# A change to a kernel

A Trainium2 kernel in raw Bass. Each change is traced through the code before it is run; then its result is given, and at the end why.

## The inputs

From the reference program:

~~~python
D_MODEL = 1024
BATCH = 1
SEQ = 256
DEPTH = 1
N_META = 16
NORM_EPS = 1e-6
HG_HEADS = 8
HG_DK = D_MODEL // HG_HEADS
HG_DV = D_MODEL // HG_HEADS
HG_WIDTH = HG_HEADS * HG_DK
HG_CHUNK = 16
MLA_HEADS = 8
QK_NOPE = 128
QK_ROPE = 64
V_HEAD = 128
Q_LORA = 256
KV_LORA = 256
ROPE_THETA = 10000.0
ATTN_BLOCK = 128
FFN_HIDDEN = ((8 * D_MODEL + 3 * 256 - 1) // (3 * 256)) * 256
IN_SIZES = (HG_WIDTH, HG_WIDTH, HG_WIDTH, HG_WIDTH,
            Q_LORA, KV_LORA, QK_ROPE,
            D_MODEL, D_MODEL)
IN_COLS = sum(IN_SIZES)
DEPTH_2 = 2
D_MIX = D_MODEL
D_CONV = D_MIX // 2
CONV_WIDTH = 31
N_HEADS = 8
HEAD_DIM = 64
D_ATTN = N_HEADS * HEAD_DIM
N_IDX_HEADS = 8
IDX_DIM = 64
TOPK_MAX = 256
Q_BLOCK = 64
POS_BLOCK = 128
LN_EPS = 1e-5
IDX_SCALE = IDX_DIM ** -0.5
IDX_W_SCALE = N_IDX_HEADS ** -0.5
DEEPNORM_ALPHA = (2.0 * DEPTH_2) ** 0.25
DEEPNORM_BETA = (8.0 * DEPTH_2) ** -0.25
D_IN = sum(IN_SIZES_2)
_drawn_inputs = setup_inputs
def setup_inputs(seed=0):
    out = dict(first_inputs(seed))
    for name, value in second_inputs(seed + 1).items():
        if name != "x":
            out[name + "_2"] = value
    return out
def setup_inputs(seed=0):
    import zlib
    import numpy as np
    out = dict(_drawn_inputs(seed))
    spreads = {}
    factors = {'b_gate': 6.228,
     'lb_logits': 2.87,
     'q_a_norm_g': 4.014,
     'kv_a_norm_g': 3.595,
     'ffn_post_g': 2.691,
     'conv_b_2': 8.0,
     'conv_ln_g_2': 8.0,
     'conv_ln_b_2': 8.0,
     'post_ln_g_2': 3.706,
     'post_ln_b_2': 4.009}
    for name, (base, spread) in spreads.items():
        noise = np.random.default_rng([zlib.crc32(name.encode()), seed]).standard_normal(out[name].shape)
        drawn = base * np.exp(spread * noise) if base else spread * noise
        out[name] = __import__('jax').numpy.asarray(drawn.astype(out[name].dtype))
    for name, factor in factors.items():
        out[name] = (out[name] * factor).astype(out[name].dtype)
    return out
~~~

## The kernel

This version passes the check below. Parts that the changes do not touch are left out, as marked.

~~~python
from contextlib import ExitStack
import numpy as np
import concourse.bass as bass
from concourse import mybir
F32 = mybir.dt.float32
F32R = mybir.dt.float32r
U32 = mybir.dt.uint32
ALU = mybir.AluOpType
ACT = mybir.ActivationFunctionType
P = 128
META = 16
SEQ = 256
L = META + SEQ
D = 1024
DC = D // P
HEADS = 8
EPS_RMS = 1e-6
EPS_LN = 1e-5
NEG = -3.0e38
# ... lines 20 to 32 left out
HD = 64
TOPK = min(256, L // 4)
ROUNDS = -(-TOPK // 8)
IDX_SCALE = float(HD) ** -0.5
# ... lines 37 to 41 left out
CONST = {}
# ... lines 43 to 48 left out
def shape_constants():
    c = np.zeros((P, N_CONST), np.float32)
    def put(name, a):
        at, n = CONST[name]
# ... lines 53 to 71 left out
    for name, first, rows in (("causal_m", 0, META), ("causal_0", META, P), ("causal_1", META + P, P)):
# ... lines 73 to 76 left out
VEC_LIST = [("mix_pre_g", 8), ("mix_post_g", 8), ("ffn_pre_g", 8), ("ffn_post_g", 8), ("b_gate", 16),
# ... lines 78 to 126 left out
def part(name, c):
    return f"{name}{c // 2}", c % 2
# ... lines 129 to 134 left out
TAPS_AT_GATE = {1: 18, 2: 23}
# ... lines 136 to 141 left out
ORDER = [(n, i) for n, k in (("c0", 2), ("c1", 2), ("kpe", 1)) for i in range(k)]
# ... lines 143 to 168 left out
CHUNK = {c: i for i, c in enumerate(ORDER)}
# ... lines 170 to 179 left out
BANK = [_g % 2 for _g in range(len(ORDER))]
# ... lines 181 to 183 left out
PS_AT = [0] * len(ORDER)
# ... lines 185 to 206 left out
def bass_blocks(nc, a, out):
    ctx = ExitStack()
    with ctx:
        def sb(name, shape, dt=F32):
            return ctx.enter_context(nc.sbuf_tensor(name, shape, dt))
        sems = {}
        def sem(name):
            if name not in sems:
                sems[name] = ctx.enter_context(nc.semaphore(name))
            return sems[name]
# ... lines 217 to 249 left out
        PS = ctx.enter_context(nc.psum_tensor("PS", [P, 8, 512], F32))
        def cst(name, rows=P):
            at, n = CONST[name]
            return const[0:rows, at:at + n]
        ident, rotm, cosT, sinT = cst("ident"), cst("rot"), cst("cos"), cst("sin")
# ... lines 255 to 292 left out
        kiT, kir, qiT, qir = z(L), z(2, L), z(4, L), z(4, L)
# ... lines 294 to 297 left out
        k2r = z(HEADS, L)
        q2, k2 = z(4, L), z(4, L)
        assert z.at <= 10752, z.at
        z = Zone(zoneB)
        q2r = z(4, L)
# ... lines 303 to 305 left out
        relu = z(2, L)
        score = z(2, L)
        rope2_a = z(2, L)
        sel = z(2, L)
# ... lines 310 to 329 left out
        def piece_views(i):
            name, m = PIECES[i]
            width, row, col, rows, n = pieces(name)[m]
            src = slot(name)[:, row * width:(row + rows) * width].rearrange("p (k n) -> p k n", n=width)[:, :, col:col + n]
            return (src,) + tuple(w[:, i % PAIRS, 0:n * rows].rearrange("p (k n) -> p k n", n=n) for w in (w_hi, w_lo))
        def out_of_psum(eng, name, m=0):
            by, count = OUT[CHUNK[name, m]]
            eng.wait_ge(sem(by), count)
        def tap_weight(l, j, c):
            return cols[:, TAP_COL[l] + CC * j + c:TAP_COL[l] + CC * j + c + 1]
        Q_TILES = [(META, P, META + P), (META + P, P, L)]
# ... lines 341 to 345 left out
        CAUSAL = {0: "causal_m", META: "causal_0", META + P: "causal_1"}
        block = ctx.enter_context(nc.Block())
        @block.sync
        def _(sp):
# ... lines 350 to 352 left out
            def free(name):
                before = PREV[name]
                if before in MLA_USED:
                    sp.wait_ge(sem("chunk_done"), CHUNK[MLA_USED[before]] + 1)
                elif before is not None:
                    sp.wait_ge(sem("w_lo"), SPLIT[before, len(pieces(before)) - 1] + 1)
            def full(name, ins):
                ins.then_inc(sem(f"slot{SLOT[name]}_full"), 16)
# ... lines 361 to 374 left out
            def load_twice(name, w, n, cols_):
                free(name)
                dst = slot(name)[:, 0:DC * (n + 64)].rearrange("p (k n) -> p k n", k=DC)
# ... lines 378 to 413 left out
        def _(pe):
# ... lines 415 to 419 left out
            def done(ins):
                ins.then_inc(sem("chunk_done"), 1)
# ... lines 422 to 434 left out
            def chunk(name, m, x, t0=0, ready=None, free=None):
# ... lines 436 to 444 left out
                rows = hi_w.shape[2]
# ... lines 446 to 546 left out
            def rope(tag, i, src, bank):
                if i >= 2:
                    pe.wait_ge(sem(f"{tag}_roped"), i - 1)
                rows, n = src.shape
                mm(PS[0:rows, bank + i % 2, 0:n], rotm[0:rows, 0:rows], src, start=True, stop=True)\
                    .then_inc(sem(f"{tag}_rope"), 1)
# ... lines 553 to 565 left out
            def attention_step(i, tag, steps, s_mm, o_mm, p_buf, pt_buf, probs, lag, o_banks):
                n = len(steps)
                if i < n:
                    if i >= 2:
                        pe.wait_ge(sem(f"{tag}_masked"), i - 1)
                    s_mm(steps[i], PS[:, 2 + i % 2, :]).then_inc(sem(f"{tag}_scores"), 1)
                j = i - lag
                if 0 <= j < n:
                    h, q0, nq, nk = steps[j]
# ... lines 575 to 582 left out
                if 0 <= j < n:
                    h, q0, nq, nk = steps[j]
# ... lines 585 to 592 left out
            def mla_scores(step, b):
                h, q0, nq, nk = step
# ... lines 595 to 683 left out
            def ffo_chunk(c):
# ... lines 685 to 689 left out
                for q in range(4):
# ... lines 691 to 693 left out
                    for i in range(hi_w.shape[1]):
# ... lines 695 to 697 left out
                        last = three(PS[:, BANK[g], PS_AT[g]:PS_AT[g] + SEQ], hi_w[:, i, :], lo_w[:, i, :], hid_hi[:, k, :], hid_lo[:, k, :],
# ... lines 699 to 703 left out
            for l in range(DEPTH2):
                T = f"L{l}"
                q_from = 0 if l == 0 else META
                n_q = L - q_from
# ... lines 708 to 710 left out
                chunk(f"{T}kw", 0, X)
                for m in range(5):
                    chunk(*part(f"{T}qi", m) if m < 4 else part(f"{T}q", 0), X, q_from)
                    out_of_psum(pe, *part(f"{T}qi", m - 1) if m else (f"{T}kw", 0))
                    rope("i", 5 * l + m, qiT[:, m - 1, q_from:L] if m else kiT[0:HD, :], 4)
                    if m == 0:
                        g = CHUNK[f"{T}kw", 1]
                        bank_free(g)
                        for t in range(2):
                            last = nc.tensor.transpose(PS[:, BANK[g], 8 * t:8 * t + 8],
                                                       kiT[HD:HD + HEADS, META + t * P:META + (t + 1) * P],
                                                       ident[HD:HD + HEADS, HD:HD + HEADS])
                        done(last)
                chunk(*part(f"{T}q", 1), X, q_from)
                pe.wait_ge(sem("i_roped"), 5 * (l + 1))
                out_of_psum(pe, *part(f"{T}a", 0))
                pe.wait_ge(sem("ki_twin"), 16 * (l + 1))
                pe.wait_ge(sem("pads"), l + 1)
                for s in range(16):
                    t, h = divmod(s, HEADS)
# ... lines 731 to 736 stand in the diff
                        n, m = IDX_FILL[s // 2]
                        chunk(*part(f"{T}{n}", m), X, q_from if n == "q" else 0)
                for i, (n, m) in enumerate(ROPE_FILL):
                    chunk(*part(f"{T}{n}", m), X, 0 if n == "v" else q_from)
                    if i == 0:
                        pe.wait_ge(sem("score"), 16 * (l + 1))
                    out_of_psum(pe, *part(f"{T}{'q' if i < 4 else 'k'}", i % 4))
                    rope("q", 8 * l + i, q2[:, i, q_from:L] if i < 4 else k2[:, i - 4, :], 4)
                out_of_psum(pe, *part(f"{T}v", 3))
                for x, (t0, n) in enumerate(KEY_CHUNKS):
                    g = CHUNK[f"{T}vt", x]
                    bank_free(g)
                    for c in range(4):
                        last = nc.tensor.transpose(PS[0:n, BANK[g], c * P:(c + 1) * P], vT2[:, c, t0:t0 + n], ident)
                    done(last)
                def dsa_attention(i):
# ... lines 753 to 760 stand in the diff
                        else:
                            pe.wait_ge(sem("meta_q"), HEADS)
                            for h in range(HEADS):
                                last = mm(b, meta_q[:, h // 2, :], k2r[:, h, 0:META], start=(h == 0), stop=(h == HEADS - 1))
                        last.then_inc(sem(f"{A}_scores"), 1)
                    j = i - DSA_LAG
                    if 0 <= j < DSA_N[l]:
                        t, h, width, _, _ = dsa_step(j)
                        if j < DSA_TILES:
                            pe.wait_ge(sem(f"{A}_exp"), j + 1)
                        else:
                            pe.wait_ge(sem("meta_p"), 1)
                        if j >= 2:
                            pe.wait_ge(sem(f"{A}_pt_out"), j - 1)
                        p, b = at2_p[:, j % (DSA_LAG + 1), :], PS[:, 4 + j % 2, :]
                        if j < DSA_TILES:
                            for k0 in range(0, width, P):
                                last = nc.tensor.transpose(b[:, k0:k0 + P], p[:, k0:k0 + P], ident)
                        else:
                            last = nc.tensor.transpose(b[0:META, 0:P], p[:, 0:META], ident)
                        last.then_inc(sem(f"{A}_pt"), 1)
                    j = i - DSA_LAG - 1
                    if 0 <= j < DSA_TILES:
                        t, h, width, _, _ = dsa_step(j)
                        pe.wait_ge(sem(f"{A}_pt_out"), j + 1)
                        if j == HEADS:
                            pe.wait_ge(sem("att_o_out"), 2 * l + 1)
                        for k0 in range(0, width, P):
# ... lines 789 to 795 stand in the diff
                    dsa_attention(s)
                    if s == CLN_STEP[l]:
                        pe.wait_ge(sem("acc_out"), 2 * l + 2)
                        pe.wait_ge(sem("first_taps"), CC)
                        for c in range(CC):
                            last = mm(PS[:, 7, 0:n_q], mean_of(CONV_C), acc[:, c, q_from:L], start=(c == 0),
                                      stop=(c == CC - 1))
                        last.then_inc(sem(f"{T}cln_mean"), 1)
                    if s == CLN_STEP[l] + 3:
                        for c in range(CC):
                            pe.wait_ge(sem(f"sq_{T}cln"), c + 1)
                            last = mm(PS[:, 7, 0:n_q], mean_of(CONV_C), cln_sq[:, c, 0:n_q], start=(c == 0),
# ... lines 808 to 814 left out
                for c in range(4):
                    if l == 0:
                        for h in (2 * c, 2 * c + 1):
                            r = slice(h % 2 * HD, h % 2 * HD + HD)
                            mm(PS[r, TURN_BANKS[c], 0:META], v2[0:META, 0, h * HD:(h + 1) * HD],
# ... lines 820 to 837 left out
            for half in range(2):
                pe.wait_ge(sem("h_post"), DC * (DEPTH2 - 1) + 4 * half + 4)
                for t in range(2):
                    g = CHUNK["out", 2 * half + t]
                    bank_free(g)
                    for c in range(4):
                        last = nc.tensor.transpose(PS[:, BANK[g], c * P:(c + 1) * P],
# ... lines 845 to 847 left out
        def _(pool):
            sub = nc.gpsimd.tensor_tensor
            def lo_piece(i):
                src, hi_w, lo_w = piece_views(i)
# ... lines 852 to 855 left out
                sub(lo_w, src, hi_w, ALU.subtract).then_inc(sem("w_lo"), 1)
# ... lines 857 to 859 left out
            def lo_x(tag, c, dst, src, hi_):
                pool.wait_ge(sem(f"hi_{tag}"), c + 1)
                sub(dst, src, hi_, ALU.subtract).then_inc(sem(f"lo_{tag}"), 1)
            def first_taps(l, c):
# ... lines 864 to 871 left out
                sub(taps, windows, w.to_broadcast([P, META, TAPS]), ALU.mult).then_inc(sem("first_tap"), 1)
# ... lines 873 to 885 left out
            pool.wait_ge(sem("chunk_done"), CHUNK["start", DC + 1] + 1)
# ... lines 887 to 942 left out
        def _(act):
            af = nc.scalar.activation
            def take(name, m, dst, f=ACT.Copy, rows=P, c0=0, n=L, view=None, count=True, ahead=True, **kw):
                g = CHUNK[name, m]
                act.wait_ge(sem("chunk_done"), g + 1)
                src = PS[0:rows, BANK[g], PS_AT[g] + c0:PS_AT[g] + c0 + n]
                ins = af(dst, view(src) if view else src, f, **kw)
                if count:
                    ins.then_inc(sem("chunk_out"), 1)
                    if g in ENDS and ahead:
                        round_piece(ENDS[g] + PAIRS)
            def round_after(name, m):
                g = CHUNK[name, m]
                act.wait_ge(sem("chunk_done"), g + 1)
                round_piece(ENDS[g] + PAIRS)
            def round_piece(i):
                if i < len(PIECES):
                    src, hi_w, _ = piece_views(i)
                    w_ready(act, PIECES[i][0])
                    af(hi_w, src, ACT.Copy).then_inc(sem("w_hi"), 1)
# ... lines 963 to 965 left out
            def split(tag, c, dst, src, ready):
                act.wait_ge(*ready)
                af(dst, src, ACT.Copy).then_inc(sem(f"hi_{tag}"), 1)
            def squares(tag, c, src, wait, n, added=False):
# ... lines 970 to 972 left out
                af(sq[:, c % 2, 0:n], src, ACT.Square).then_inc(sem(f"sq_{tag}"), 1)
            def std(tag, sums, bank, eps, dst, guard=None):
# ... lines 975 to 978 left out
                af(dst, PS[:, bank, 0:dst.shape[1]], ACT.Sqrt, bias=eps).then_inc(sem(f"std_{tag}"), 1)
# ... lines 980 to 990 left out
            af(x_rs, x_sums, ACT.Sqrt, scale=1.0 / D, bias=eps_rms).then_inc(sem("x_std"), 1)
            act.wait_ge(sem("x_inv"), 1)
            for half in range(2):
                cols_ = slice(512 * half, 512 * half + 512)
                af(x_nrm[:, 0, cols_], x_tok[:, 0, cols_], ACT.Copy, scale=x_rs[:, 0:1]).then_inc(sem(f"x_nrm{half}"), 1)
            act.wait_ge(sem("cols_in"), 16)
            for c in range(DC):
                act.wait_ge(sem("x_turned"), c + 1)
                af(x_hi[:, c, :], PS[:, 4 + c % 4, 0:L], ACT.Copy, scale=vec("mix_pre_g", c)).then_inc(sem("hi_pre"), 1)
# ... lines 1000 to 1041 left out
            def attention_step(i, tag, steps, s_buf, p_buf, pt_buf, r_buf, o_of, lag, late):
                n = len(steps)
                def exp():
                    h, q0, nq, nk = steps[i]
                    act.wait_ge(sem(f"{tag}_masked"), i + 1)
# ... lines 1047 to 1054 left out
                if 0 <= j < n:
                    h, q0, nq, nk = steps[j]
# ... lines 1057 to 1060 left out
                    af(pt_buf[:, j % 2, 0:width], PS[:, 4 + j % 2, 0:width], ACT.Copy).then_inc(sem(f"{tag}_pt_out"), 1)
                j = i - lag - 1
                if 0 <= j < n:
                    h, q0, nq, nk = steps[j]
                    act.wait_ge(sem(f"{tag}_o"), j + 1)
                    dst = o_of(h, q0, nq)
# ... lines 1067 to 1070 left out
                    else:
                        af(dst, PS[:, 6 + j % 2, 0:nq], ACT.Copy).then_inc(sem(f"{tag}_o_out"), 1)
                if i < n and late:
                    exp()
                if i < n and not late:
                    h, q0, nq, nk = steps[i]
                    act.wait_ge(sem(f"{tag}_inv"), i + 1)
                    af(p_buf[0:nq, i % (lag + 1), 0:nk], p_buf[0:nq, i % (lag + 1), 0:nk], ACT.Copy,
                       scale=r_buf[0:nq, i % 8, 1:2]).then_inc(sem(f"{tag}_probs"), 1)
# ... lines 1080 to 1112 left out
            for h in range(HEADS):
                act.wait_ge(sem("mla_o_out"), 2 * h + 2)
                af(x_hi[:, h, META:L], o_mla[:, h, :], ACT.Copy).then_inc(sem("hi_mla"), 1)
            warm(ACT.Sqrt)
            for h in range(HEADS):
                g = CHUNK["o", h]
                act.wait_ge(sem("chunk_done"), g + 1)
                af(o_sq[:, h, :], PS[:, BANK[g], 0:SEQ], ACT.Square).then_inc(sem("sq_hg"), 1)
# ... lines 1121 to 1135 left out
            for c in range(DC):
                g = CHUNK[part("mix", c)]
                squares("post", c, PS[:, BANK[g], PS_AT[g]:PS_AT[g] + SEQ],
                        lambda: act.wait_ge(sem("chunk_done"), g + 1), SEQ, added=True)
                round_piece(ENDS[g] + PAIRS)
            std("post", DC - 1, 2, eps_rms, nrm[:, 0, 0:SEQ])
            for c in range(DC):
                act.wait_ge(sem("h_mid"), c + 1)
                if c % 2:
                    af(u_t[:, c // 2, 0:SEQ], hT[:, c, META:L], ACT.Copy, scale=vec("ffn_pre_g", c))
                af(x_hi[:, c, META:L], hT[:, c, META:L], ACT.Copy, scale=vec("ffn_pre_g", c)).then_inc(sem("hi_fpre"), 1)
# ... lines 1147 to 1161 left out
            for c in range(DC):
# ... lines 1163 to 1166 left out
                squares("fpost", c, PS[:, BANK[g], PS_AT[g]:PS_AT[g] + SEQ],
                        lambda: act.wait_ge(sem("chunk_done"), g + 1), SEQ, added=True)
                round_piece(SPLIT[f"ffo{2 * c + 1}", 1] + PAIRS)
            std("fpost", DC - 1, 2, eps_rms, nrm[:, 0, 0:SEQ])
            for c in range(DC):
                split("L0h", c, x_hi[:, c, :], hT[:, c, :], (sem("h_ready"), c + 1))
            for l in range(DEPTH2):
                T = f"L{l}"
                q_from = 0 if l == 0 else META
                n_q = L - q_from
                def take_acc(pair):
                    act.wait_ge(sem(f"{T}tap"), 2 * TAPS * (pair + 1))
                    af(acc[:, 2 * pair:2 * pair + 2, META:L], PS[:, 6 + pair, :].rearrange("p (c t) -> p c t", c=2),
                       ACT.Copy).then_inc(sem("acc_out"), 1)
                for half in range(2):
                    for c in (2 * half, 2 * half + 1):
# ... lines 1183 to 1192 stand in the diff
                        act.wait_ge(sem("pads"), l + 1)
                        act.dma_start(kir[HD:P, 1, :], kir[0:HD, 0, :]).then_inc(sem("ki_twin"), 16)
                def take_proj(n, m):
                    dst = dict(q=q2[:, m, q_from:L], k=k2[:, m, :], v=vT2[:, m, :], zc=szc[:, m, q_from:L],
                               za=sza[:, m, q_from:L])[n]
                    take(*part(f"{T}{n}", m), dst, n=L if n in ("k", "v") else n_q)
                for n, m in IDX_FIRST:
                    take_proj(n, m)
                for s in range(16):
                    t, h = divmod(s, HEADS)
                    nk = Q_TILES[t][2]
# ... lines 1204 to 1217 stand in the diff
                            r = slice(h % 2 * HD, h % 2 * HD + HD)
                            af(meta_q[r, h // 2, h * META:(h + 1) * META], q2r[r, h // 2, 0:META], ACT.Copy)\
                                .then_inc(sem("meta_q"), 1)
                for x, (t0, n) in enumerate(KEY_CHUNKS):
                    take(f"{T}vt", x, v2[0:n, x, :], rows=n, n=512)
                def dsa_attention(i):
                    A = f"{T}att"
                    j = i - DSA_LAG
                    if 0 <= j < DSA_N[l]:
                        width = dsa_step(j)[2]
                        act.wait_ge(sem(f"{A}_pt"), j + 1)
                        if j >= DSA_TILES:
                            af(meta_pt[0:META, :], PS[0:META, 4 + j % 2, 0:P], ACT.Copy).then_inc(sem(f"{A}_pt_out"), 1)
                        else:
                            if j >= 2:
                                act.wait_ge(sem(f"{A}_o"), j - 1)
                            af(at2_pt[:, j % 2, 0:width], PS[:, 4 + j % 2, 0:width], ACT.Copy).then_inc(sem(f"{A}_pt_out"), 1)
                    if i < DSA_N[l]:
                        nk = dsa_step(i)[4]
                        act.wait_ge(sem(f"{A}_masked"), i + 1)
                        if i > DSA_LAG:
                            act.wait_ge(sem(f"{A}_pt"), i - DSA_LAG)
                        af(at2_p[:, i % (DSA_LAG + 1), 0:nk], at2_s[:, i % 2, 0:nk], ACT.Exp, scale=-1.0,
                           bias=at2_min[:, i:i + 1], accum_out=at2_sum[:, i:i + 1]).then_inc(sem(f"{A}_exp"), 1)
                for s in range(DSA_N[l] + DSA_LAG + 1):
                    dsa_attention(s)
                    if s == DSA_N[l] + DSA_LAG:
                        out_of_psum(act, *part(f"{T}za", 2))
                        af(szc[:, :, q_from:L], szc[:, :, q_from:L], ACT.Silu).then_inc(sem("z_gates"), 1)
                        for c in range(CC):
                            act.wait_ge(sem(f"{T}cln_scaled"), c + 1)
                            af(ycat[:, c, q_from:L], acc[:, c, q_from:L], ACT.Silu, scale=vec("conv_ln_g_2", 4 * l + c),
                               bias=vec("conv_ln_b_2", 4 * l + c)).then_inc(sem("c_silu"), 1)
                        af(sza[:, 0:3, q_from:L], sza[:, 0:3, q_from:L], ACT.Silu).then_inc(sem("z_gates"), 1)
                    for n, m in z_chunks(l, s):
                        last = (n, m) == ("za", 3)
                        take(*part(f"{T}{n}", m), (szc if n == "zc" else sza)[:, m, q_from:L],
                             ACT.Silu if last else ACT.Copy, n=n_q, ahead=not last)
                    if s == CLN_STEP[l] - 1:
                        take_acc(1)
                    if s == CLN_STEP[l] + 2:
                        for c in range(CC):
                            act.wait_ge(sem(f"{T}cln_centred"), c + 1)
                            af(cln_sq[:, c, 0:n_q], acc[:, c, q_from:L], ACT.Square).then_inc(sem(f"sq_{T}cln"), 1)
                    if s == CLN_STEP[l] + 4:
                        std(f"{T}cln", 1, 7, eps_ln, nrm[:, 0, 0:n_q])
                act.wait_ge(sem("chunk_done"), CHUNK[f"{T}za1", 1] + 1)
# ... lines 1265 to 1274 left out
                af(sq[:, 0, 0:n_q], PS[:, 5, 0:n_q], ACT.Square).then_inc(sem("pln_m2"), 1)
                round_after(*part(f"{T}wo", DC - 1))
                act.wait_ge(sem("pln_z"), pln(l, "var"))
                af(sq[:, 1, 0:n_q], sq[:, 1, 0:n_q], ACT.Sqrt, bias=eps_ln).then_inc(sem("std_pln"), 1)
# ... lines 1279 to 1288 left out
        def _(dve):
            v = nc.vector
            order = [0]
            def link(ins):
                order[0] += 1
                ins.then_inc(sem("dve_order"), 1)
                dve.wait_ge(sem("dve_order"), order[0])
# ... lines 1296 to 1303 left out
            v.tensor_tensor_reduce(out=x_nrm[:, 1, :], in0=x, in1=x, scale=1.0, scalar=0.0, op0=ALU.mult,
                                   op1=ALU.add, accum_out=x_sums[:, 1:2]).then_inc(sem("x_sums"), 1)
# ... lines 1306 to 1310 left out
            for half in range(2):
                cols_ = slice(512 * half, 512 * half + 512)
                for t, rows, x in ((1, P, x_tok[:, 1, cols_]), (2, META, m_tok[0:META, 0, cols_])):
                    v.tensor_scalar(x_nrm[0:rows, t, cols_], x, x_rs[0:rows, t:t + 1], None, ALU.mult)\
                        .then_inc(sem(f"x_nrm{half}"), 1)
            for i in range(BY_DVE):
                src, hi_w, _ = piece_views(i)
                w_ready(dve, PIECES[i][0])
                v.tensor_copy(hi_w, src).then_inc(sem("first_w_hi"), 1)
            dve.wait_ge(sem("cols_in"), 16)
            for c in range(DC):
                dve.wait_ge(sem("hi_pre"), c + 1)
                v.scalar_tensor_tensor(out=x_lo[:, c, :], in0=PS[:, 4 + c % 4, 0:L], scalar=vec("mix_pre_g", c),
                                       in1=x_hi[:, c, :], op0=ALU.mult, op1=ALU.subtract).then_inc(sem("lo_pre"), 1)
            l0 = cols[:, VEC["lb_logits"]:VEC["lb_logits"] + 8]
            l1 = cols[:, VEC["lb_logits"] + 8:VEC["lb_logits"] + 16]
            link(v.tensor_tensor(lb_m, l0, l1, ALU.max))
            v.tensor_tensor(lb_e0, l0, lb_m, ALU.subtract).then_inc(sem("lb_shift"), 1)
            v.tensor_tensor(lb_e1, l1, lb_m, ALU.subtract).then_inc(sem("lb_shift"), 1)
            def rstd(tag, count, buf):
                dve.wait_ge(sem(f"std_{tag}"), count)
                link(v.reciprocal(buf, buf))
            def add_squares(tag, total=nrm[:, 0, 0:SEQ], square=lambda c: sq[:, c % 2, 0:SEQ]):
                for c in range(1, DC - 1):
# ... lines 1335 to 1337 left out
                    v.tensor_tensor(total, total if c > 1 else square(0), square(c), ALU.add).then_inc(sem(f"sum_{tag}"), 1)
            def split(tag, dst, src):
                v.tensor_copy(dst, src).then_inc(sem(f"hi_{tag}"), 1)
            for tag, b, first, name in (("cq", 0, 0, "q_a_norm_g"), ("ckv", 1, 2, "kv_a_norm_g")):
                rstd(tag, 1, nrm[:, b, :])
                for c in range(2):
                    v.scalar_tensor_tensor(out=c_nrm[:, first + c, :], in0=c_raw[:, first + c, :],
                                           scalar=vec(name, c), in1=nrm[:, b, :],
                                           op0=ALU.mult, op1=ALU.mult).then_inc(sem("c_nrm"), 1)
            def rope(tag, i, src, dsts, t0, n, ta, bank):
                rows = src.shape[0]
                rot_, cos_ = PS[0:rows, bank + i % 2, 0:n], ta[0:rows, i % 2, 0:n]
                v.tensor_tensor(cos_, src, cosT[0:rows, t0:t0 + n], ALU.mult)
                dve.wait_ge(sem(f"{tag}_rope"), i + 1)
                v.tensor_tensor(rot_, rot_, sinT[0:rows, t0:t0 + n], ALU.mult).then_inc(sem(f"{tag}_rope_out"), 1)
                dve.wait_ge(sem(f"{tag}_rope_out"), i + 1)
                at = 0
# ... lines 1355 to 1360 stand in the diff
            out_of_psum(dve, "wqb", 11)
            for i in range(4):
                rope("mla", i, qpe[:, i, :], [qpe[:, i, :]], META, SEQ, rope_a, 6)
            dve.wait_ge(sem("mla_pads"), 1)
            rope("mla", 4, kpe, [kpr[0:HD, 0, :], kpr[HD:P, 1, :]], 0, L, rope_a, 6)
            def attention_step(i, tag, steps, scale, mask_of, s_buf, r_buf, lag):
                if i < len(steps):
                    h, q0, nq, nk = steps[i]
                    dve.wait_ge(sem(f"{tag}_scores"), i + 1)
                    if i >= 2:
                        dve.wait_ge(sem(f"{tag}_exp"), i - 1)
                    v.tensor_tensor_reduce(out=s_buf[0:nq, i % 2, 0:nk], in0=PS[0:nq, 2 + i % 2, 0:nk],
                                           in1=mask_of(q0, nq, nk), scale=-scale, scalar=BIG,
                                           op0=ALU.add, op1=ALU.min,
                                           accum_out=r_buf[0:nq, i % 8, 0:1]).then_inc(sem(f"{tag}_masked"), 1)
# ... lines 1376 to 1381 left out
            link(v.tensor_tensor(lb_m, lb_e0, lb_e1, ALU.add))
            link(v.reciprocal(lb_m, lb_m))
            link(v.tensor_tensor(lb, lb_e0, lb_m, ALU.mult))
            link(v.tensor_scalar(oml, lb, -1.0, 1.0, ALU.mult, ALU.add))
            def forget(h):
                v.tensor_scalar(hf[:, h, :], hf[:, h, :], oml[:, h:h + 1], lb[:, h:h + 1], ALU.mult, ALU.add)\
                    .then_inc(sem("f_ready"), 1)
            for s in range(MLA_N):
                attention_step(s, "mla", MLA_STEPS, MLA_SCALE, lambda q0, nq, nk: cst(CAUSAL[q0])[0:nq, :], att_s, att_r, 0)
# ... lines 1391 to 1394 left out
            for half in range(2):
# ... lines 1396 to 1399 left out
                s = slice(1088 * half, 1088 * half + 1088)
                v.tensor_scalar(flat["k"][:, s], flat["f"][:, s], -1.0, 1.0, ALU.mult, ALU.add)\
                    .then_inc(sem("level_ready"), 1)
            dve.wait_ge(sem("mla_o"), MLA_N)
            out_of_psum(dve, "vT", HEADS - 1)
            lvl = cst("level").rearrange("p (l n) -> p l n", n=P)
            blocks = [flat["f"]]
            at = 0
            for lv in range(4):
                n = HEADS * L >> (lv + 1)
                blocks.append(tree[:, at:at + n])
                at += n
# ... lines 1412 to 1414 left out
            for lv in range(LEVELS + 1):
                for half in range(2):
                    for b in range(2):
                        i = 4 * lv + 2 * half + b
                        dve.wait_ge(sem("level_done"), i + 1)
                        dst = scoresT[:, 8 * half + 4 * b:8 * half + 4 * b + 4, :]
                        src = PS[:, 2 + 2 * half + b, :].rearrange("p (j n) -> p j n", n=P)
                        m = lvl[:, lv:lv + 1, :].to_broadcast([P, 4, P])
                        if lv == 0:
                            v.tensor_tensor(dst, src, m, ALU.mult).then_inc(sem("level_masked"), 1)
                        else:
                            v.copy_predicated(dst, m.bitcast(U32), src).then_inc(sem("level_masked"), 1)
# ... lines 1427 to 1457 left out
                    v.tensor_tensor(k_lo, k_lo, hi_, ALU.mult).then_inc(sem("level_ready"), 1)
            for h in range(HEADS):
                g = CHUNK["S", h]
                dve.wait_ge(sem("chunk_done"), g + 1)
                link(v.tensor_copy(S1[:, h, :], PS[:, BANK[g], 0:P]))
                v.scalar_tensor_tensor(out=S2[:, h, :], in0=S1[:, h, :], scalar=t128[:, h, 0:1],
                                       in1=PS[:, BANK[g], P:2 * P], op0=ALU.mult, op1=ALU.add).then_inc(sem("state"), 1)
# ... lines 1465 to 1468 left out
            for pair in range(HEADS // 2):
                rstd("hg", pair + 1, PS[:, 2 + pair, :])
                rs = PS[:, 2 + pair, :].rearrange("p (a b) -> p a b", a=2)
                for h in (0, 1):
                    ins = v.scalar_tensor_tensor(out=rs[:, h, :], in0=o_h[:, 2 * pair + h, :], scalar=vec("hg_norm_g", 0),
# ... lines 1474 to 1482 left out
            dve.wait_ge(sem("chunk_done"), CHUNK["mlo3", 1] + 1)
            for c in range(DC):
                g = CHUNK[part("hgo", c)]
                dve.wait_ge(sem("chunk_done"), g + 1)
                y = PS[:, BANK[g], 0:SEQ]
                link(v.tensor_tensor(y, y, gates[:, c, :], ALU.mult))
                v.tensor_tensor(ya[:, c, :], y, y_mla[:, c, :], ALU.add).then_inc(sem("gated"), 1)
            add_squares("post")
            rstd("post", 1, nrm[:, 0, 0:SEQ])
            def add_normed(name, gain, by, then=None):
                for c in range(DC + 1):
                    if c < DC:
# ... lines 1495 to 1497 left out
                        v.scalar_tensor_tensor(out=y, in0=y, scalar=vec(gain, c), in1=nrm[:, 0, 0:SEQ],
                                               op0=ALU.mult, op1=ALU.mult).then_inc(sem("dve_order"), 1)
                    if c:
                        g = CHUNK[name(c - 1)]
                        y = PS[:, BANK[g], PS_AT[g]:PS_AT[g] + SEQ]
                        dve.wait_ge(sem("dve_order"), order[0] - (c < DC))
                        v.tensor_tensor(hT[:, c - 1, META:L], hT[:, c - 1, META:L], y, ALU.add).then_inc(sem(by), 1)
# ... lines 1505 to 1517 left out
            def scaled(j, up_):
                g = CHUNK[ffi_chunk(j, up_)]
                y = PS[:, BANK[g], 0:SEQ]
                dve.wait_ge(sem("chunk_done"), g + 1)
                return y, v.tensor_tensor(y, y, nrm[:, 1, 0:SEQ], ALU.mult)
            for j in range(0, FC, 2):
                for i in (j, j + 1):
                    scaled(i, 0)[1].then_inc(sem("f_gate"), 1)
                for i in (j, j + 1):
                    y, ins = scaled(i, 1)
                    link(ins)
                    out_of_psum(dve, *ffi_chunk(i, 0))
                    v.tensor_tensor(hid[:, i % 4, :], hid[:, i % 4, :], y, ALU.mult).then_inc(sem("gated"), 1)
# ... lines 1531 to 1534 left out
            link(v.tensor_copy(hT[:, :, 0:META], meta_rows[:, :].rearrange("p (c t) -> p c t", c=DC)))
            add_normed(lambda c: ("ffo", c), "ffn_post_g", "h_ready")
            v.memset(upad[:, :, 0:TAPS - 1], 0.0)
            v.memset(top8[:, :, :], NEG)
            for l in range(DEPTH2):
                T = f"L{l}"
                q_from = 0 if l == 0 else META
                n_all = L - q_from
                def taps(first, last):
                    for i in range(first, last):
                        pair, j, c = i // (2 * TAPS), i % (2 * TAPS) // 2, i // (2 * TAPS) * 2 + i % 2
                        w, total = tap_weight(l, j, c), PS[:, 6 + pair, i % 2 * SEQ:i % 2 * SEQ + SEQ]
                        if j == 0:
                            ins = v.tensor_scalar(total, upad[:, c, META:L], w, vec("conv_b_2", 4 * l + c), ALU.mult, ALU.add)
                        else:
                            dve.wait_ge(sem(f"{T}tap"), i - 1)
                            ins = v.scalar_tensor_tensor(out=total, in0=upad[:, c, META + j:j + L], scalar=w, in1=total,
                                                         op0=ALU.mult, op1=ALU.add)
                        ins.then_inc(sem(f"{T}tap"), 1)
                def gate_u(c):
                    out_of_psum(dve, *part(f"{T}g", c))
                    g = CHUNK[part(f"{T}a", c)]
                    dve.wait_ge(sem("chunk_done"), g + 1)
                    v.tensor_tensor(upad[:, c, TAPS - 1:TAPS - 1 + L], PS[:, BANK[g], 0:L], gsig[:, c, :], ALU.mult)\
                        .then_inc(sem("gated"), 1)
                    dve.wait_ge(sem("gated"), OUT[g][1])
                at = 0
                for c in range(CC):
                    gate_u(c)
                    if c in TAPS_AT_GATE:
                        taps(at, TAPS_AT_GATE[c])
                        at = TAPS_AT_GATE[c]
                for i in range(5):
# ... lines 1568 to 1579 stand in the diff
                    dve.wait_ge(sem("relu"), 16 * l + s + 1)
# ... lines 1581 to 1594 stand in the diff
                    for t in range(2):
                        nk = Q_TILES[t][2]
                        dve.wait_ge(sem("top"), 4 * (ROUNDS * l + r) + 2)
                        if r == ROUNDS - 1 and TOPK % 8:
                            link(v.memset(top8[:, t, TOPK % 8:8], NEG))
# ... lines 1600 to 1617 stand in the diff
                        v.tensor_tensor(src(c), src(c), PS[:, bank_, 0:n_all], ALU.subtract).then_inc(sem(f"{tag}_centred"), 1)
                def scale(tag, count, src):
                    rstd(tag, 1, nrm[:, 0, 0:n_all])
                    dve.wait_ge(sem(f"sq_{tag}"), count)
                    for c in range(count):
                        v.tensor_tensor(src(c), src(c), nrm[:, 0, 0:n_all], ALU.mult).then_inc(sem(f"{tag}_scaled"), 1)
                def normed(t):
                    link(v.reciprocal(at2_sum[:, HEADS * t:HEADS * t + HEADS], at2_sum[:, HEADS * t:HEADS * t + HEADS]))
                    dve.wait_ge(sem(f"{T}att_o"), HEADS * t + HEADS)
                    inv = at2_sum[:, HEADS * t:HEADS * t + HEADS].rearrange("p (h o) -> p h o", o=1)
                    v.tensor_tensor(o_tok[:, t, :].rearrange("p (h d) -> p h d", h=HEADS),
                                    PS[:, 6, :].rearrange("p (h d) -> p h d", h=HEADS),
                                    inv.to_broadcast([P, HEADS, HD]), ALU.mult).then_inc(sem("att_o_out"), 1)
                for s in range(DSA_N[l] + DSA_LAG + 1):
                    A = f"{T}att"
                    if s < DSA_N[l]:
                        t, h, _, _, nk = dsa_step(s)
                        dve.wait_ge(sem(f"{A}_scores"), s + 1)
                        if s >= 2:
                            dve.wait_ge(sem(f"{A}_exp"), s - 1)
                        v.tensor_tensor_reduce(out=at2_s[:, s % 2, 0:nk], in0=PS[:, 2 + s % 2, 0:nk],
# ... lines 1639 to 1644 stand in the diff
                            last = DSA_TILES
                            p = at2_p[:, last % (DSA_LAG + 1), 0:META]
                            link(v.reciprocal(at2_sum[:, last:last + 1], at2_sum[:, last:last + 1]))
                            v.tensor_scalar(p, p, at2_sum[:, last:last + 1], None, ALU.mult).then_inc(sem("meta_p"), 1)
                    if s in (HEADS + DSA_LAG, DSA_TILES + DSA_LAG):
                        dve.wait_ge(sem(f"{A}_exp"), s - DSA_LAG)
                        normed(s // HEADS - 1)
                    if s < CLN_STEP[l]:
                        a_, b_ = (at + x * (CC * TAPS - at) // CLN_STEP[l] for x in (s, s + 1))
                        taps(a_, b_)
                    if s == CLN_STEP[l] + 1:
                        centre(f"{T}cln", CC, lambda c: acc[:, c, q_from:L], 7)
                    if s == CLN_STEP[l] + 5:
                        scale(f"{T}cln", CC, lambda c: acc[:, c, q_from:L])
                dve.wait_ge(sem("z_gates"), 2 * l + 1)
                for c in range(CC):
                    dve.wait_ge(sem("c_silu"), CC * l + c + 1)
                    v.tensor_tensor(ycat[:, c, q_from:L], ycat[:, c, q_from:L], szc[:, c, q_from:L], ALU.mult)\
                        .then_inc(sem("y"), 1)
                dve.wait_ge(sem("z_gates"), 2 * l + 2)
                out_of_psum(dve, *part(f"{T}za", 3))
                for c in range(CC):
                    dve.wait_ge(sem("o_turned"), 4 * l + c + 1)
                    v.tensor_tensor(ycat[:, CC + c, q_from:L], PS[:, TURN_BANKS[c], q_from:L], sza[:, c, q_from:L],
                                    ALU.mult).then_inc(sem("y"), 1)
                n = n_all
                z = [zT[:, c, q_from:L] for c in range(DC)]
                h = [hT[:, c, q_from:L] for c in range(DC)]
                y = [PS[:, BANK[CHUNK[part(f"{T}wo", c)]], 0:n] for c in range(DC)]
# ... lines 1674 to 1677 left out
                def step(name, ins):
                    steps.append(name)
                    ins.then_inc(sem("pln_z"), 1)
                def residual(c):
                    step(f"h{c}", v.scalar_tensor_tensor(out=z[c], in0=h[c], scalar=ALPHA, in1=shift,
                                                         op0=ALU.mult, op1=ALU.subtract))
                def shifted(c):
                    dve.wait_ge(sem("chunk_done"), CHUNK[part(f"{T}wo", c)] + 1)
                    after(f"h{c}")
                    step(f"z{c}", v.tensor_tensor(z[c], z[c], y[c], ALU.add))
                steps = []
                dve.wait_ge(sem("chunk_done"), CHUNK[part(f"{T}wo", 0)] + 1)
                step("z0", v.scalar_tensor_tensor(out=z[0], in0=h[0], scalar=ALPHA, in1=y[0], op0=ALU.mult, op1=ALU.add))
# ... lines 1691 to 1732 left out
def columns_of(inputs):
    rows = [np.asarray(inputs[name]).reshape(-1, P) for name, _ in VEC_LIST]
# ... lines 1735 to 1751 left out
~~~

## The check

Each version is built for the chip and then run in the instruction-level simulator with its race detector on. The run must end, and the outputs must be finite and agree with the reference within bounds. A version can fail by a data race, a semaphore race, a deadlock, NaN or inf, wrong values, a read of memory that it has not written, or a refusal by the build. The simulator fills memory that was never written with NaN and refuses most reads of bytes that still belong to an earlier tile. The race detector takes semaphore waits and drains, with what follows from them, as order. Queue order serves between TensorE's matmuls and transposes, except in the row-tile case below; on another engine it does not order a compute instruction's write after an earlier compute instruction's read, whatever the distance. It also counts as data races, when nothing orders them, two engines on one PSUM bank and 32-partition quadrant, reads included; two matmuls from different row tiles of one tiling mode into one bank and quadrant; and two Pool instructions in which different Q7 cores both read or both write the same 16 partitions, the cores being counted from each operand's start partition. A wait on an engine's compute instruction covers its earlier compute instructions. Most reads of SBUF or PSUM bytes last written under another tensor's name are refused, padding included.

## Change 1, to the kernel above

~~~diff
--- before.py
+++ after.py
@@ -731,6 +731,8 @@
                     q0, nq, nk = Q_TILES[t]
                     if s >= 2:
                         pe.wait_ge(sem("relu"), 16 * l + s - 1)
+                    if s % HEADS == 2:
+                        pe.wait_ge(sem("score"), 16 * l + s - 1)
                     mm(PS[:, 2 + s % 2, 0:nk], qir[:, h // 2, q0:q0 + nq], kir[:, h % 2, 0:nk], start=True, stop=True)\
                         .then_inc(sem("idx"), 1)
                     if s % 2:
@@ -753,8 +755,10 @@
                     A = f"{T}att"
                     if i < DSA_N[l]:
                         t, h, _, q0, nk = dsa_step(i)
-                        if i >= 2:
-                            pe.wait_ge(sem(f"{A}_masked"), i - 1)
+                        if i:
+                            pe.wait_ge(sem(f"{A}_masked"), max(i - 1, 1))
+                        if i < HEADS:
+                            pe.wait_ge(sem("q_roped"), 8 * l + 5 + i // 2)
                         b = PS[:, 2 + i % 2, 0:nk]
                         if i < DSA_TILES:
                             last = mm(b, q2r[:, h // 2, q0:q0 + P], k2r[:, h, 0:nk], start=True, stop=True)
@@ -789,7 +793,7 @@
                             last = mm(PS[:, 6, h * HD:(h + 1) * HD], at2_pt[:, j % 2, k0:k0 + P],
                                       v2[:, k0 // P, h * HD:(h + 1) * HD], start=(k0 == 0), stop=(k0 == width - P))
                         last.then_inc(sem(f"{A}_o"), 1)
-                pe.wait_ge(sem("q_roped"), 8 * (l + 1))
+                pe.wait_ge(sem("q_roped"), 8 * l + 7)
                 out_of_psum(pe, f"{T}vt", 2)
                 pe.wait_ge(sem("acc_out"), 2 * l + 1)
                 for s in range(DSA_N[l] + DSA_LAG + 1):
@@ -1183,10 +1187,28 @@
                         take(*part(f"{T}g", c), gsig[:, c, :], ACT.Sigmoid)
                     for c in (2 * half, 2 * half + 1):
                         round_after(*part(f"{T}a", c))
+                def beside(i, src):
+                    rows, n = src.shape
+                    af(PS[0:rows, 2 + i % 2, 0:n], src, ACT.Copy).then_inc(sem("beside"), 1)
+                def beside_chunk(i, name, m, n, rows=P):
+                    g = CHUNK[name, m]
+                    act.wait_ge(sem("chunk_done"), g + 1)
+                    if i < 2:
+                        out_of_psum(act, *part(f"{T}a", 0))
+                    else:
+                        act.wait_ge(sem("i_roped"), 5 * l + i - 1)
+                    beside(5 * l + i, PS[0:rows, BANK[g], 0:n])
+                def beside_q(i):
+                    if i >= 2:
+                        act.wait_ge(sem("q_roped"), 8 * l + i - 1)
+                    beside(i, q2[:, i, q_from:L] if i < 4 else k2[:, i - 4, :])
+                beside_chunk(0, f"{T}kw", 0, L, rows=HD)
                 take(f"{T}kw", 0, kiT[0:HD + HEADS, :], rows=HD + HEADS)
+                beside_chunk(1, *part(f"{T}qi", 0), n_q)
                 take(*part(f"{T}qi", 0), qiT[:, 0, q_from:L], n=n_q)
                 take(f"{T}kw", 1, idx_w, n=16, view=lambda s: s.rearrange("p (t n) -> p t n", t=2), scale=IDX_W_SCALE)
                 for i in range(1, 4):
+                    beside_chunk(1 + i, *part(f"{T}qi", i), n_q)
                     take(*part(f"{T}qi", i), qiT[:, i, q_from:L], n=n_q)
                     if i == 1:
                         act.wait_ge(sem("i_roped"), 5 * l + 1)
@@ -1204,14 +1226,21 @@
                     act.wait_ge(sem("idx"), 16 * l + s + 1)
                     if s >= 2:
                         act.wait_ge(sem("score"), 16 * l + s - 1)
-                    af(relu[:, s % 2, 0:nk], PS[:, 2 + s % 2, 0:nk], ACT.Relu, scale=IDX_SCALE)\
+                    b = PS[:, 2 + s % 2, 0:nk]
+                    af(relu[:, s % 2, 0:nk] if h else b, b, ACT.Relu, scale=IDX_SCALE)\
                         .then_inc(sem("relu"), 1)
                     if s % 2:
                         take_proj(*IDX_FILL[s // 2])
                     if s == 7:
                         take_acc(0)
+                out_of_psum(act, *part(f"{T}k", 3))
+                act.wait_ge(sem("relu"), 16 * (l + 1))
+                for i in range(2):
+                    beside_q(i)
                 for i, (n, m) in enumerate(ROPE_FILL):
                     take_proj(n, m)
+                    if i < 6:
+                        beside_q(i + 2)
                     if i >= 4 and l == 0:
                         act.wait_ge(sem("q_roped"), i - 3)
                         for h in (2 * (i - 4), 2 * (i - 4) + 1):
@@ -1355,6 +1384,21 @@
                 for dst in dsts:
                     r = slice(at, at + dst.shape[0])
                     ins = v.tensor_tensor(dst, ta[r, i % 2, 0:n], PS[r, bank + i % 2, 0:n], ALU.add)
+                    at += dst.shape[0]
+                ins.then_inc(sem(f"{tag}_roped"), 1)
+            def rope_cos(i, j, rows, t0, n):
+                dve.wait_ge(sem("beside"), j + 1)
+                v.tensor_tensor(rope2_a[0:rows, i % 2, 0:n], PS[0:rows, 2 + i % 2, 0:n], cosT[0:rows, t0:t0 + n], ALU.mult)
+            def rope_sin(tag, i, k, dsts, t0, n):
+                rows = sum(dst.shape[0] for dst in dsts)
+                rot_ = PS[0:rows, 4 + i % 2, 0:n]
+                dve.wait_ge(sem(f"{tag}_rope"), k + 1)
+                v.tensor_tensor(rot_, rot_, sinT[0:rows, t0:t0 + n], ALU.mult).then_inc(sem(f"{tag}_rope_out"), 1)
+                dve.wait_ge(sem(f"{tag}_rope_out"), k + 1)
+                at = 0
+                for dst in dsts:
+                    r = slice(at, at + dst.shape[0])
+                    ins = v.tensor_tensor(dst, rope2_a[r, i % 2, 0:n], PS[r, 4 + i % 2, 0:n], ALU.add)
                     at += dst.shape[0]
                 ins.then_inc(sem(f"{tag}_roped"), 1)
             dve.wait_ge(sem("late_in"), 48)
@@ -1568,12 +1612,12 @@
                     taps(at, TAPS_AT_ROPE[i])
                     at = TAPS_AT_ROPE[i]
                     if i == 0:
-                        out_of_psum(dve, f"{T}kw", 0)
                         dve.wait_ge(sem("pads"), l + 1)
-                        rope("i", 5 * l, kiT[0:HD, :], [kir[0:HD, 0, :]], 0, L, rope2_a, 4)
+                        rope_cos(5 * l, 13 * l, HD, 0, L)
+                        rope_sin("i", 5 * l, 5 * l, [kir[0:HD, 0, :]], 0, L)
                     else:
-                        out_of_psum(dve, *part(f"{T}qi", i - 1))
-                        rope("i", 5 * l + i, qiT[:, i - 1, q_from:L], [qir[:, i - 1, q_from:L]], q_from, n_all, rope2_a, 4)
+                        rope_cos(5 * l + i, 13 * l + i, P, q_from, n_all)
+                        rope_sin("i", 5 * l + i, 5 * l + i, [qir[:, i - 1, q_from:L]], q_from, n_all)
                 for s in range(16):
                     t, h = divmod(s, HEADS)
                     q0, nq, nk = Q_TILES[t]
@@ -1581,14 +1625,14 @@
                     if s:
                         dve.wait_ge(sem("score"), 16 * l + s)
                     total = PS[:, 4 + t, 0:nk]
-                    v.scalar_tensor_tensor(out=total if h < HEADS - 1 else score[:, t, 0:nk], in0=relu[:, s % 2, 0:nk],
+                    v.scalar_tensor_tensor(out=total if h < HEADS - 1 else score[:, t, 0:nk], in0=relu[:, s % 2, 0:nk] if h else PS[:, 2 + s % 2, 0:nk],
                                            scalar=idx_w[:, t, h:h + 1], in1=cst(CAUSAL[q0]) if h == 0 else total,
                                            op0=ALU.mult, op1=ALU.add).then_inc(sem("score"), 1)
                     if s in TAPS_AT_IDX:
                         taps(at, TAPS_AT_IDX[s])
                         at = TAPS_AT_IDX[s]
                 dve.wait_ge(sem("score"), 16 * (l + 1))
-                for r in range(ROUNDS):
+                def top_round(r):
                     for t in range(2):
                         nk = Q_TILES[t][2]
                         v.max(top8[:, t, :], score[:, t, 0:nk]).then_inc(sem("top"), 1)
@@ -1600,18 +1644,27 @@
                         v.match_replace(score[:, t, 0:nk], in_to_replace=top8[:, t, :], in_values=score[:, t, 0:nk],
                                         imm_value=NEG).then_inc(sem("top"), 1)
                     dve.wait_ge(sem("top"), 4 * (ROUNDS * l + r) + 4)
-                    if r < 8:
-                        m = r % 4
-                        out_of_psum(dve, *part(f"{T}{'q' if r < 4 else 'k'}", m))
-                        if r < 4:
-                            rope("q", 8 * l + r, q2[:, m, q_from:L], [q2r[:, m, q_from:L]], q_from, n_all, rope2_a, 4)
-                        else:
-                            rope("q", 8 * l + r, k2[:, m, :], [k2r[0:HD, 2 * m, :], k2r[HD:P, 2 * m + 1, :]],
-                                 0, L, rope2_a, 4)
-                for t in range(2):
+                def q_cos(i):
+                    rope_cos(i, 13 * l + 5 + i, P, *((q_from, n_all) if i < 4 else (0, L)))
+                def q_sin(i):
+                    m = i % 4
+                    if i < 4:
+                        rope_sin("q", i, 8 * l + i, [q2r[:, m, q_from:L]], q_from, n_all)
+                    else:
+                        rope_sin("q", i, 8 * l + i, [k2r[0:HD, 2 * m, :], k2r[HD:P, 2 * m + 1, :]], 0, L)
+                def selected(t):
                     q0, nq, nk = Q_TILES[t]
-                    link(v.tensor_scalar(sel[:, t, 0:nk], score[:, t, 0:nk], NEG, NEG, ALU.not_equal, ALU.mult))
-                    link(v.tensor_tensor(sel[:, t, 0:nk], sel[:, t, 0:nk], cst(CAUSAL[q0]), ALU.min))
+                    b = PS[:, 4 + t, 0:nk]
+                    dve.wait_ge(sem("q_roped"), 8 * l + 7 + t)
+                    link(v.tensor_scalar(b, score[:, t, 0:nk], NEG, NEG, ALU.not_equal, ALU.mult))
+                    link(v.tensor_tensor(sel[:, t, 0:nk], b, cst(CAUSAL[q0]), ALU.min))
+                for r in range(ROUNDS):
+                    top_round(r)
+                    if r:
+                        q_cos(r - 1)
+                        if r < ROUNDS - 1:
+                            q_sin(r - 1)
+                selected(0)
                 def centre(tag, count, src, bank_):
                     dve.wait_ge(sem(f"{tag}_mean"), 1)
                     for c in range(count):
@@ -1639,6 +1692,9 @@
                                                in1=sel[:, t, 0:nk] if s < DSA_TILES else cst("causal_m"),
                                                scale=-ATT_SCALE, scalar=BIG, op0=ALU.add, op1=ALU.min,
                                                accum_out=at2_min[:, s:s + 1]).then_inc(sem(f"{A}_masked"), 1)
+                    if s == 0:
+                        q_sin(ROUNDS - 2)
+                        selected(1)
                     if s == DSA_N[0]:
                         dve.wait_ge(sem(f"{A}_exp"), DSA_N[l])
                         if l == 0:
~~~

### Trace

1. Hunks in order.
 - PE idx loop: extra wait on `score` at s%8==2.
 - PE attention: wait `masked >= max(i-1,1)` for i>=1, plus `q_roped >= 8l+5+i//2` for i<8.
 - PE attention entry: `q_roped` wait lowered from 8l+8 to 8l+7.
 - ACT: `beside` copies the rope sources into PSUM banks 2 and 3, new semaphore `beside`.
 - ACT idx loop: relu for h==0 stays in PSUM bank 2; eight `beside_q` calls follow.
 - DVE: `rope_cos` and `rope_sin` split the old rope; the index ropes use them.
 - DVE score: in0 comes from PSUM for h==0.
 - DVE top-k: rounds become `top_round`; `selected(t)` uses PSUM bank 4+t as scratch.
 - DVE attention: after s==0, `q_sin(7)` and `selected(1)`.
 TOPK is min(256, 68)=68, so ROUNDS=9.

2. Is bank 2 safe with the in-place relu? At s=0 (and s=8) ACT writes `PS[:, 2, 0:nk]` in place after `idx`, and DVE reads it after `relu >= 16l+s+1`, incrementing `score` to 16l+1 (16l+9). PE next writes bank 2 at s=2 (s=10) and waits `score >= 16l+s-1`, which is 16l+1 (16l+9). For s=4 and so on, bank 2 is read only by ACT and `relu >= 16l+s-1` covers that. Both trips match.

3. Operands of the h==0 score: in0 PSUM, in1 `cst(CAUSAL[q0])` in SBUF, out PSUM bank 4+t. For h>0, in0 is SBUF and in1 PSUM. The Trainium skill states that a VectorE instruction may take only one tensor input from PSUM; each form has one. `selected` reads SBUF then PSUM plus SBUF. `rope_cos` reads PSUM and SBUF; the final add reads `rope2_a` and PSUM. All legal, all fp32. ACT reads and writes PSUM legally.

4. Index ropes, parity. l=0: `beside(0..4)` uses banks 2,3,2,3,2; l=1: indices 5..9 use 3,2,3,2,3. `rope_cos(5l+i)` reads 2+(5l+i)%2 and `rope_sin` reads 4+(5l+i)%2, the bank PE's `rope("i", 5l+m)` writes. The counts: 5+8=13 per layer, so the DVE waits are 1..5, 6..13, then 14..18. ACT issues exactly in that order, and only ACT increments `beside`.

5. Does a new `beside` overwrite a bank still being read? For i>=2 ACT waits `i_roped >= 5l+i-1`: at i=2, rope 0 is finished, and a wait on a DVE instruction covers its earlier cos read. The same chain orders `rope2_a` slot reuse: cos(i) waits on beside(i), which waited on roped(i-2). For i<2 ACT waits `out_of_psum(act, a0)`, released by `gate_u(0)` on DVE, queued after all DVE work of the previous stage, so earlier DVE readers and, through what they waited for, the printed PE writers of banks 2 and 3 are behind. Bank overrides for the chunks are left out.

6. Can these waits cycle? ACT at beside(2) waits for rope 0: PE has issued it after `chunk qi0` and the take of kw0, both earlier on ACT; DVE needs beside 1 and `pads`. beside(3) needs rope 1, issued by PE right after chunk qi1 and the take of qi0. beside(4) needs rope 2, issued after chunk qi2 and the take of qi1. Each requirement is earlier in ACT's queue. No cycle.

7. RAW inside the split rope: cos has no increment, but the sin multiply follows it on DVE, increments `{tag}_rope_out`, and DVE waits for k+1 before the add. The check's rule that a wait covers earlier instructions orders cos too.

8. q ropes: ACT waits `out_of_psum(k,3)` and `relu >= 16(l+1)` before beside_q(0) and (1). The k projections must be in the idx lists, because the PE loop over ROPE_FILL gives every non-v chunk `q_from`, which k cannot use. Bank 2's last DVE reader, s=8, is behind ACT's own wait at s=10, `score >= 16l+9`. Reading q2/k2 follows k3's count, given that k3 is last of those; its list is left out.

9. Interleaving: ACT at ROPE_FILL i takes a chunk, then beside_q(i+2) waits `q_roped >= 8l+i+1`. i=0 needs sin(0) at round r=1, with PE rope 0 issued after chunk 0 and `score >= 16(l+1)`. i=5 needs sin(5), with PE rope 5 issued after chunk 5, already taken by ACT. PE's chunk i needs at most the take of chunk i-2 for two banks; that take waits at most for rope i-3. The vt takes need only chunks. No cycle.

10. Rounds: r=1..8 issue cos 0..7, while sin runs for 0..6; sin(7) waits for s==0. cos(7) uses slot 1, and sin(5), its last reader, is finished through beside_q(7). Nothing printed in between rewrites slot 1.

11. `selected(0)` writes bank 4 after `q_roped >= 8l+7`: ropes 0,2,4,6, the bank-4 users, are done, and rope 7 is in bank 5. `selected(1)` waits 8l+8, issued just before by sin(7). Linked instructions order scratch write, read and `sel` write.

12. Attention start. Score step 0 writes bank 2 after 8l+7, which covers cos(6). Step 1 writes bank 3, read by cos(7): it waits `masked >= 1`, and masked(0) follows cos(7) on DVE. Steps 2 and 3 wait masked 1 and 2. Heads 0 to 7 need q rope h//2 and k rope 4+h//2, count 8l+5+h//2: exactly the new wait; heads 6 and 7 get 8l+8. Does PE stall DVE? masked(0) needs score step 0 alone, so sin(7) follows without PE's step 6.

13. Banks 4 and 5 against the probability transposes: j=0 writes bank 4 after exp(0), hence after masked(0) and `selected(0)`. j=1 writes bank 5 after exp(1), hence after masked(1), which is queued after sin(7) and `selected(1)`. Tile 1 of `sel` is first read at s=8. Ordered.

14. masked(0) now precedes reads of `rope2_a` slot 1 and `score[:,1]`. Where `at2_s`, `at2_p` and `at2_sum` lie is in left-out lines, so an overlap cannot be ruled in or out.

15. Removed waits: DVE no longer waits `out_of_psum` for kw/qi/q/k, and no longer reads kiT, qiT, q2 or k2. PE keeps its own. `idx_w` is ordered because ACT's take of kw1 precedes relu, on which DVE waits. Writing q2 in layer 1 follows beside reads that DVE has already waited on.

16. Weighing: no printed line breaks an order, a count or an operand rule. The riskiest access is score step 1 in bank 3 against cos(7); `pe.wait_ge(sem(f"{A}_masked"), max(i - 1, 1))` closes it. Residual doubt is the hidden placement of the attention buffers and chunk banks. The forecast is a pass.

Verdict before the run: it passes the check (chance of passing: 82 in 100).

### Result

The version passed the check.

## Why change 1 passed

A near version failed with a data race:

~~~text
RaceCondition: Single-core race (core 0)
WRITE(PS) without proper synchronization with prior op READ(PS) which is DVE instruction #593, but this WRITE is only synchronized with DVE instructions through #592.
Prior Instruction I-11475 : DVE TensorTensor wait:S[q_rope_out]>=8 out=[dt.float32@zoneA_set+8024:[[10752, 64], [1, 272]]] in=[dt.float32@zoneB_set+6160:[[13440, 64], [1, 272]], dt.float32@PS_set+2560:[[4096, 64], [1, 272]]] op=AluOpType.add 
[cut]
~~~

From that version to this one:

~~~diff
--- before.py
+++ after.py
@@ -1656,4 +1656,5 @@
                     q0, nq, nk = Q_TILES[t]
                     b = PS[:, 4 + t, 0:nk]
+                    dve.wait_ge(sem("q_roped"), 8 * l + 7 + t)
                     link(v.tensor_scalar(b, score[:, t, 0:nk], NEG, NEG, ALU.not_equal, ALU.mult))
                     link(v.tensor_tensor(sel[:, t, 0:nk], b, cst(CAUSAL[q0]), ALU.min))
~~~

The weak point is `selected(1)`, which uses PSUM bank 5 as scratch: `b = PS[:, 4 + t, 0:nk]` with t=1. Just before it stands `q_sin(ROUNDS - 2)`, that is `q_sin(7)`, and its two final adds read bank 5.

`rope_sin` waits on `q_rope_out` before the adds, but nothing inside it waits after them; only the last add increments `q_roped`. The version that passes adds `dve.wait_ge(sem("q_roped"), 8 * l + 7 + t)`, which is 8 for l=0, t=1, so both adds are complete before the scratch write.

The near version lacks only this line. Its message names a DVE add with `q_rope_out>=8` reading `PS_set+2560`, and 2560 / 512 = 5, the bank of rope 7. That add is #593; its offset lies below the partition step of 4096, so it starts at partition 0 and is the first of the two adds. The write is ordered only through #592, the sin multiply that raised `q_rope_out` to 8. The later PSUM writer is cut from the message, but the one line that differs stands directly before the `tensor_scalar` in `selected(1)`, the next printed write to bank 5, and the `link` on that instruction orders everything after it.

The deciding rule comes from the check: outside TensorE, queue order does not order a compute instruction's write after an earlier compute instruction's read. For t=0 the `top` waits of the last round already cover `q_sin(6)`, so there the line adds nothing.

On a chip. No chip run of this version is shown, and a pass in the simulator leaves that open.

The trace in hindsight. The forecast was right. Step 11 decided it: `selected(1)` waits for 8l+8, the count that the last add of `q_sin(7)` raises. Step 16 ranked the bank 3 access above it, while the near run broke at bank 5. Steps 5 and 9 relied on chunk banks, step 8 on the idx lists, steps 12 and 13 on `dsa_step`, all in left-out lines. Step 14 left the placement of the attention buffers open; the pass settles that for the simulator.

To carry over. When a PSUM bank read by a Vector instruction is reused as scratch by the next Vector instruction, check for a wait on a semaphore raised by the last reader, since a wait placed before that reader does not cover it.
